# A change to a kernel

A Trainium2 kernel in raw Bass. Each change is traced through the code before it is run; then its result is given, and at the end why.

## The inputs

From the reference program:

~~~python
D_MODEL = 2048
BATCH = 1
SEQ = 512
DEPTH = 1
GRID_W = 64
CTX_LEN = 256
MLA_HEADS = 6
MLA_NOPE = 128
MLA_ROPE = 64
MLA_V = 128
MLA_Q_LORA = 512
MLA_KV_LORA = 256
ML_HEADS = 4
ML_DH = 192
ML_CHUNK = 64
ML_CONV = 3
NA_HEADS = 4
NA_DH = 128
NA_KR = 8
NA_KC = 16
D_FF = 256 * ((8 * D_MODEL // 3 + 255) // 256)
FFN_CONV = 3
ROPE_BASE = 10000.0
EPS = 1e-6
Q_BLOCK = 128
N_MOD = 6
MLA_W = MLA_HEADS * MLA_V
ML_W = ML_HEADS * ML_DH
NA_W = NA_HEADS * NA_DH
D_MIX = MLA_W + ML_W + NA_W
IN_SIZES = (MLA_Q_LORA, MLA_KV_LORA, MLA_ROPE, ML_W, ML_W, ML_W, ML_W, 2 * ML_HEADS, 2 * ML_HEADS, NA_W, NA_W, NA_W)
D_IN = sum(IN_SIZES)
IN_OFFSETS = tuple(sum(IN_SIZES[:i + 1]) for i in range(len(IN_SIZES) - 1))
kernel_name = 'hybrid_mla_mlstm_natten_convffn_dit'
_drawn_inputs = setup_inputs
def setup_inputs(seed: int = 0) -> dict:
    key = jax.random.key(seed)
    ks = jax.random.split(key, 25)
    f32 = jnp.float32
    L = DEPTH
    def nrm(i, shape, scale):
        return jax.random.normal(ks[i], shape, f32) * scale
    return {
        'x': nrm(0, (BATCH, SEQ, D_MODEL), 1.0),
        'c': nrm(1, (BATCH, D_MODEL), 1.0),
        'ctx': nrm(2, (BATCH, CTX_LEN, D_MODEL), 1.0),
        'c_ctx': nrm(3, (D_MODEL,), 1.0),
        'ada_w': nrm(4, (L, D_MODEL, N_MOD * D_MODEL), 0.5 * D_MODEL ** -0.5),
        'ada_b': nrm(5, (L, N_MOD * D_MODEL), 0.02),
        'norm1_g': 1.0 + nrm(6, (L, D_MODEL), 0.02),
        'norm2_g': 1.0 + nrm(7, (L, D_MODEL), 0.02),
        'w_in': nrm(8, (L, D_MODEL, D_IN), D_MODEL ** -0.5),
        'mla_q_norm': 1.0 + nrm(9, (L, MLA_Q_LORA), 0.02),
        'mla_kv_norm': 1.0 + nrm(10, (L, MLA_KV_LORA), 0.02),
        'mla_w_uq': nrm(11, (L, MLA_Q_LORA, MLA_HEADS * (MLA_NOPE + MLA_ROPE)), MLA_Q_LORA ** -0.5),
        'mla_w_uk': nrm(12, (L, MLA_KV_LORA, MLA_HEADS * MLA_NOPE), MLA_KV_LORA ** -0.5),
        'mla_w_uv': nrm(13, (L, MLA_KV_LORA, MLA_HEADS * MLA_V), MLA_KV_LORA ** -0.5),
        'ml_conv_w': nrm(14, (L, ML_CONV, 2 * ML_W), ML_CONV ** -0.5),
        'ml_conv_b': nrm(15, (L, 2 * ML_W), 0.02),
        'ml_i_bias': nrm(16, (L, 2, ML_HEADS), 0.1),
        'ml_f_bias': jnp.linspace(3.0, 6.0, ML_HEADS, dtype=f32) + nrm(17, (L, 2, ML_HEADS), 0.1),
        'na_rpb': nrm(18, (L, NA_HEADS, 2 * NA_KR - 1, 2 * NA_KC - 1), 0.1),
        'w_out': nrm(19, (L, D_MIX, D_MODEL), D_MIX ** -0.5),
        'ffn_w_up': nrm(20, (L, D_MODEL, 2 * D_FF), D_MODEL ** -0.5),
        'ffn_conv_w': nrm(21, (L, FFN_CONV, 2 * D_FF), FFN_CONV ** -0.5),
        'ffn_conv_b': nrm(22, (L, 2 * D_FF), 0.02),
        'ffn_w_down': nrm(23, (L, D_FF, D_MODEL), D_FF ** -0.5),
        'final_norm_g': 1.0 + nrm(24, (D_MODEL,), 0.02),
    }
def setup_inputs(seed=0):
    import zlib
    import numpy as np
    out = dict(_drawn_inputs(seed))
    spreads = {}
    factors = {'ctx': 3.367,
     'ada_b': 2.983,
     'norm1_g': 8.0,
     'norm2_g': 8.0,
     'mla_q_norm': 8.0,
     'mla_kv_norm': 8.0,
     'mla_w_uq': 3.843,
     'mla_w_uk': 4.146,
     'ml_conv_w': 2.955,
     'ml_conv_b': 64.0,
     'ml_i_bias': 28.896,
     'na_rpb': 8.0,
     'ffn_conv_b': 8.0,
     'final_norm_g': 8.212}
    for name, (base, spread) in spreads.items():
        noise = np.random.default_rng([zlib.crc32(name.encode()), seed]).standard_normal(out[name].shape)
        drawn = base * np.exp(spread * noise) if base else spread * noise
        out[name] = __import__('jax').numpy.asarray(drawn.astype(out[name].dtype))
    for name, factor in factors.items():
        out[name] = (out[name] * factor).astype(out[name].dtype)
    return out
~~~

## The kernel

This version passes the check below. Parts that the changes do not touch are left out, as marked.

~~~python
from contextlib import ExitStack
import concourse.bass as bass
from concourse import mybir
F32 = mybir.dt.float32
F32R = mybir.dt.float32r
ACT = mybir.ActivationFunctionType
ALU = mybir.AluOpType
AX_X = mybir.AxisListType.X
P = 128
DM, SEQ, CTX = 2048, 512, 256
TOK = SEQ + CTX
KT = DM // P
# ... lines 13 to 21 left out
FT = DFF // P
GROUPS = 4
GT = FT // GROUPS
# ... lines 25 to 65 left out
CONVS = [u for u, kind in enumerate(KINDS) if kind == "conv"]
VU = [u for u, kind in enumerate(KINDS) if kind == "value"]
# ... lines 68 to 76 left out
    def at(self, name, shape, offset, dt=F32):
        per = 4
        for n in shape[1:]:
            per *= n
        assert offset + per <= self.size, (name, offset, per)
        return self.nc.alloc_sbuf_tensor_at(name, shape, dt, offset=self.base + offset)
GROUND = 210688
# ... lines 84 to 88 left out
def build_program(nc, A, out):
    outer = ExitStack()
    with outer:
        def sb(name, shape, dt=F32, ctx=outer):
            return ctx.enter_context(nc.sbuf_tensor(name, shape, dt))
        def ps(name, shape, ctx):
            return ctx.enter_context(nc.psum_tensor(name, shape, F32))
# ... lines 96 to 110 left out
        ground = Arena(nc, nc.sbuf_base, GROUND)
        lat = dict(wq=ground.at("a_w_uq", [P, Q_LORA // P, MLA_H * (NOPE + ROPE)], RING_F + 14336),
                   ql=ground.at("a_q_lat", [P, Q_LORA // P, SEQ], RING_F + 6144),
                   kl=ground.at("a_kv_lat", [P, KV_LORA // P, TOK], RING_F), gq=gq, gk=gk,
                   qg=ground.at("a_q_g_times", [P, Q_LORA // P, SEQ], QG_AT), sums=ground.at("a_square_sums", [P, SEQ], SUMS_AT),
                   w_ld=sem("a_weights_loaded"), q_ld=sem("a_q_loaded"), k_ld=sem("a_kv_loaded"), qg_ok=sem("a_q_g_done"),
                   sq_ok=sem("a_square_done"), qs_ok=sem("a_q_square_summed"))
        early = dict(x_hi=ground.at("x_hi", [P, KT, SEQ], T_X, F32R), x_lo=ground.at("x_lo", [P, KT, SEQ], T_X + 32768, F32R),
                     x_raw=ground.at("x_under_low", [P, KT, SEQ], T_X + 32768),
                     raw=ground.at("f_raw0", [P, KT, P], T_W0), w_hi=ground.at("f_hi0", [P, KT, P], T_W0 + 8192, F32R),
                     w_lo=ground.at("f_lo0", [P, KT, P], T_W0 + 16384, F32R),
# ... lines 122 to 130 left out
        stage_tail(nc, A, out, ground, ps, sem, ones, eps, mod, sc_ffn, gfcol, early)
def stage_front(nc, A, sb, ps, sem, pool_sem, proj, vtok, ones, eps, mod, bias_ada, g1col, g2col, gfcol, sc_ffn, lat):
# ... lines 133 to 137 left out
    with ExitStack() as ctx:
        start = nc.sbuf_base
        hn = sb("hn", [P, 2, KT, TOK], F32R, ctx)
        hn_hi, hn_lo = hn[:, 0, :, :], hn[:, 1, :, :]
# ... lines 142 to 145 left out
        w_hi = [sb(f"i_hi{s}", [P, KT, P], F32R, ctx) for s in range(2)]
        w_lo = [sb(f"i_lo{s}", [P, KT, P], F32R, ctx) for s in range(2)]
# ... lines 148 to 156 left out
        pt = [ps(f"i_ps{s}", [P, 1024], ctx) for s in range(2)]
# ... lines 158 to 163 left out
        wf_hi = w_hi[1][:, 0:3 * NF, :].rearrange("p (s j) m -> p s j m", s=3)
        wf_lo = w_lo[1][:, 0:3 * NF, :].rearrange("p (s j) m -> p s j m", s=3)
# ... lines 166 to 218 left out
        slot_free, done, last = [], [0, 0], [None, None]
# ... lines 220 to 227 left out
        with nc.Block() as block:
# ... lines 229 to 293 left out
            def split_hi(act, u, s, i):
# ... lines 295 to 297 left out
                nc.scalar.activation(w_hi[s][:, :, :], raw[s][:, :, :], ACT.Copy).then_inc(hi_ok, 1)
# ... lines 299 to 305 left out
            def context_low(act, u):
                if width_of(u) == TOK:
# ... lines 308 to 310 left out
                    nc.scalar.activation(st[slot][:, SEQ:TOK], pt[s][:, TOK:1024], ACT.Copy).then_inc(low_ok, 1)
            def take(act, u):
# ... lines 313 to 318 left out
                if KINDS[u] == "conv":
# ... lines 320 to 322 left out
                    nc.scalar.activation(st[slot][:, 0:w], pt[s][:, 0:w], ACT.Identity, bias=cw[:, c, 3:4],
                                         scale=cw[:, c, 1:2]).then_inc(mid_ok, 1)
                elif KINDS[u] == "window":
                    nc.scalar.activation(st[slot][:, 0:SEQ].rearrange("p (b r c) -> p r b c", r=ROWS, b=QT),
                                         pt[s][:, 0:SEQ].rearrange("p (r b c) -> p r b c", r=ROWS, b=QT), ACT.Copy,
                                         scale=NA_SCALE).then_inc(ps_ok[s], 1)
                else:
                    nc.scalar.activation(st[slot][:, 0:w], pt[s][:, 0:w], ACT.Sigmoid if KINDS[u] == "gate" else ACT.Copy
# ... lines 331 to 351 left out
            def first_out(act, e, n):
# ... lines 353 to 359 left out
                if n < 2:
                    nc.scalar.activation(t[:, :], pt[n][:, 0:TOK], ACT.Copy).then_inc(ev_ok, 1)
                elif n < NFB:
                    nc.scalar.activation(t[:, 0:SEQ], px[:, n - 2, :], ACT.Copy).then_inc(half_ok, 1)
                    nc.scalar.activation(t[:, SEQ:TOK], pt[n - 2][:, TOK:1024], ACT.Copy).then_inc(ev_ok, 1)
# ... lines 365 to 369 left out
            def _(act):
# ... lines 371 to 386 left out
                for j in range(KT):
# ... lines 388 to 396 left out
                    nc.scalar.activation(hn_hi[:, j, :], x32(j), ACT.Copy).then_inc(hh, 1)
                split_hi(act, 0, 0, 0)
                act.wait_ge(tr, KT)
                for e, n in enumerate(ORDER):
# ... lines 401 to 428 left out
            def split_lo(dve, u, s):
# ... lines 430 to 432 left out
                nc.vector.tensor_tensor(w_lo[s][:, :, :], raw[s][:, :, :], w_hi[s][:, :, :].bitcast(F32),
# ... lines 434 to 445 left out
            def _(dve):
# ... lines 447 to 462 left out
                for j in range(KT):
# ... lines 464 to 474 left out
                    for n, (a, b) in enumerate(((0, SEQ), (SEQ, TOK))):
# ... lines 476 to 486 left out
                    nc.vector.tensor_tensor(hn_lo[:, j, :], x32(j), hn_hi[:, j, :].bitcast(F32),
# ... lines 488 to 491 left out
                def context(u):
                    if width_of(u) == TOK:
                        s, slot = u % 2, (u + NF) % 2
                        dve.wait_ge(low_ok, u + 1)
                        nc.vector.tensor_tensor(pt[s][:, SEQ:TOK], pt[s][:, SEQ:TOK], st[slot][:, SEQ:TOK], ALU.add).then_inc(ctx_ok, 1)
                def outer_taps(u):
# ... lines 498 to 503 left out
                    for w in (0, 2):
                        for n, (a, b) in enumerate(spans):
                            to, frm = (slice(a + 1, b), slice(a, b - 1)) if w == 0 else (slice(a, b - 1), slice(a + 1, b))
                            y = st[slot][:, to]
                            ins = nc.vector.scalar_tensor_tensor(y, pt[s][:, frm], cw[:, c, w:w + 1], y, ALU.mult, ALU.add)
                            if w == 2 and n == len(spans) - 1:
                                ins.then_inc(ps_ok[s], 1)
                            else:
                                ins.then_inc(tap_ok, 1)
                                taps += 1
                            if n == 0 and w == 2 and len(spans) == 2 or w == 0 and n == len(spans) - 1:
                                dve.wait_ge(tap_ok, taps)
                for i in range(PAIRS):
                    split_lo(dve, 2 * i + 1, 1)
                    if i < KT:
                        ada_step(dve, i, 0)
                        ada_step(dve, i, 1)
                    context(2 * i)
                    outer_taps(2 * i)
                    if i < PAIRS - 1:
                        split_lo(dve, 2 * i + 2, 0)
                    if i < KT:
                        ada_step(dve, i, 2)
                        ada_step(dve, i, 3)
                    context(2 * i + 1)
                    outer_taps(2 * i + 1)
                    if i <= KT:
                        continue
                    r = i - KT - 1
                    dve.wait_ge(turn, r + 1)
                    at = slice(r * KT // 2, (r + 1) * KT // 2)
                    nc.vector.tensor_tensor(
                        mod[:, 2 * KT:6 * KT, 0].rearrange("p (g m) -> p g m", g=4)[:, :, at],
                        px[:, 2:4, :].rearrange("p b (m g w) -> p g (b m) w", m=4, g=4)[:, :, :, 0],
                        bias_ada[:, 2 * KT:6 * KT].rearrange("p (g m) -> p g m", g=4)[:, :, at], ALU.add).then_inc(mod_ok, 1)
                dve.wait_ge(mod_ok, 2)
                nc.vector.scalar_tensor_tensor(sc_ffn[:, :], mod[:, 4 * KT:5 * KT, 0], 1.0, g2col[:, :], ALU.add,
                                               ALU.mult).then_inc(mod_ok, 1)
                dve.wait_ge(lat["sq_ok"], 1)
                for k in range(1, Q_LORA // P):
                    if k >= 2:
                        dve.wait_ge(lat["qs_ok"], k - 1)
                    nc.vector.tensor_tensor(lat["sums"][:, 0:SEQ], lat["ql"][:, 0, :] if k == 1 else lat["sums"][:, 0:SEQ],
                                            lat["ql"][:, k, :], ALU.add).then_inc(lat["qs_ok"], 1)
            def product(pe, i, s, both):
                u = 2 * i + s
                pe.wait_ge(lo_ok, u + 1)
                if isinstance(u, int) and u < 2:
                    pe.wait_ge(ev_ok, 2 * (u + 1))
                else:
                    pe.wait_ge(ps_ok[s], i)
                halves = pt[s][:, SEQ:1024].rearrange("p (a t) -> p a t", a=2)
                for k in range(KT):
                    for n, (w, x) in enumerate(((w_hi, hn_hi), (w_hi, hn_lo), (w_lo, hn_hi))):
                        flags = dict(start=(k == 0 and n == 0), stop=(k == KT - 1 and n == 2))
                        mm = nc.tensor.matmul(pt[s][:, 0:SEQ], w[s][:, k, :], x[:, k, 0:SEQ], **flags)
                        if both and n == 0:
                            mm = nc.tensor.matmul(halves, w[s][:, k, :], hn[:, :, k, SEQ:TOK], start=(k == 0), stop=False,
                                                  skip_group_check=True)
                        if both and n == 2:
                            mm = nc.tensor.matmul(pt[s][:, SEQ:TOK], w[s][:, k, :], x[:, k, SEQ:TOK], start=False,
                                                  stop=(k == KT - 1), skip_group_check=True)
                mm.then_inc(mm_ok, 1)
            def first_products(pe, k, part):
                pe.wait_ge(hl, k + 1)
                pe.wait_ge(wfl, k + 1)
                if k == 0:
                    pe.wait_ge(rt, 2)
                for e, t in tuple(enumerate(ORDER))[part]:
                    lat = pt[t][:, 0:SEQ] if t < 2 else px[:, t - 2, :]
                    for n, (w, x) in enumerate(((wf_hi, hn_hi), (wf_hi, hn_lo), (wf_lo, hn_hi))):
                        flags = dict(start=(k == 0 and n == 0), stop=(k == KT - 1 and n == 2))
                        mm = nc.tensor.matmul(lat, w[:, k % 3, t, :], x[:, k, 0:SEQ], **flags)
                        if t < NFB:
                            c = pt[t][:, SEQ:TOK] if t < 2 else pt[t - 2][:, TOK:1024]
                            flags["start"] = flags["start"] and t < 2
                            mm = nc.tensor.matmul(c, w[:, k % 3, t, :], x[:, k, SEQ:TOK], skip_group_check=True, **flags)
                    if k == KT - 1 and e < NF - 1:
                        mm.then_inc(pro_t, 1)
                if e == NF - 1:
                    mm.then_inc(pro_mm, 1)
            def ada_block(pe, j):
                if j >= 1:
                    pe.wait_ge(row_ok, j)
                    pe.wait_ge(md, 3 * j)
                for h in range(2):
                    b = 2 * j + h
                    pe.wait_ge(blk_ld[b % RING], 16 * (b // RING + 1))
                    for r in range(HB):
                        n = HB * h + r
                        q = 32 * (n % 4)
                        mm = nc.tensor.matmul(px[q:q + 32, 3, 0:2 * P], cs[:, n, :], ring[:, b % RING, r * 2 * P:(r + 1) * 2 * P],
                                              start=(n < 4), stop=(n >= KT - 4), skip_group_check=True)
                    mm.then_inc(ada_mm, 1)
            def ada_column(pe, j):
                pe.wait_ge(row_ok, j + 1)
                for n in range(2):
                    at = 2 * P + 4 * (j % 2) + 2 * n
                    mm = nc.tensor.matmul(px[:, 3, at:at + 2], st[j % 2][:, n * P:(n + 1) * P], pick2[:, :], start=True,
                                          stop=True, skip_group_check=True)
                mm.then_inc(tr, 1)
            @block.tensor
            def _(pe):
                pe.wait_ge(const, 3)
                pe.wait_ge(acc_ok, KT)
                nc.tensor.matmul(px[:, 0, :], ones[:, :], ssum[:, 0:SEQ], start=True, stop=True)
                nc.tensor.matmul(px[:, 1, 0:CTX], ones[:, :], ssum[:, SEQ:TOK], start=True, stop=True).then_inc(ss_mm, 1)
                pe.wait_ge(silu_ok, 1)
# ... lines 612 to 655 left out
                def ada_rows(r):
# ... lines 657 to 660 left out
                    for n in range(2):
                        for g in range(4):
                            a = r * 1024 + n * 512
                            mm = nc.tensor.matmul(px[32 * g:32 * g + 32, n, :], ones[:, 0:32], acc[g][:, a:a + 512],
                                                  start=True, stop=True, skip_group_check=True)
# ... lines 666 to 693 left out
def stage_mix(nc, A, sb, ps, sem, proj, vtok, mix, ones, eps, front, spent, ends, lat, early):
    rrow = nc.dram_tensor("rrow", [2 * ML_H, KEYT, SEQ], F32, kind="Internal").ap()
    with ExitStack() as ctx:
# ... lines 697 to 701 left out
        ml = dict(q=arena.at("l_q", [HALF, 2 * ML_H, SEQ], ML_AT + 40960),
# ... lines 703 to 708 left out
        na = dict(q=arena.at("n_q", [P, NA_H, SEQ], 0), k=arena.at("n_k", [P, NA_H, TOK], 8192),
# ... lines 710 to 717 left out
def stage_mla(nc, A, arena, ps, sem, proj, ones, eps, ident, rqs, rows_st, front, spent, ends, ml, lat):
# ... lines 719 to 781 left out
    with ExitStack() as c2:
# ... lines 783 to 785 left out
        with nc.Block() as block:
# ... lines 787 to 826 left out
            def _(act):
# ... lines 828 to 843 left out
                for j, (kind, n) in enumerate(JOBS):
# ... lines 845 to 967 left out
            def _(pe):
                for j, (kind, n) in enumerate(JOBS):
                    if j == 2:
                        pe.wait_ge(qs_ok, QK - 1)
                        for t in range(QT):
                            mm = nc.tensor.matmul(sum_ps[0][:, t:t + 1], sums[:, t * P:(t + 1) * P], ones[:, 0:1],
                                                  start=True, stop=True, skip_group_check=True)
# ... lines 975 to 1022 left out
def stage_heads(nc, A, arena, ps, sem, proj, vtok, mix, ident, ones, rqs, rows_st, mla, ml, na, early):
    with ExitStack() as ctx:
# ... lines 1025 to 1036 left out
        w_hi, w_lo, w_raw = early["w_hi"], early["w_lo"], early["raw"]
# ... lines 1038 to 1053 left out
        with nc.Block() as block:
# ... lines 1055 to 1126 left out
            def _(dve):
# ... lines 1128 to 1130 left out
                def after(u):
                    two.finish(dve, u)
                    if u == 11:
                        dve.wait_ge(early["hi_ok"], 1)
                        nc.vector.tensor_tensor(w_lo[:, :, :], w_raw[:, :, :], w_hi[:, :, :].bitcast(F32),
# ... lines 1136 to 1160 left out
            def _(act):
# ... lines 1162 to 1178 left out
                def after(u):
                    if u == 10:
                        act.wait_ge(early["w_ld"], 16)
                        nc.scalar.activation(w_hi[:, :, :], w_raw[:, :, :], ACT.Copy).then_inc(early["hi_ok"], 1)
# ... lines 1183 to 1192 left out
def softmax(nc, arena, at, sem, tag, heads, score, v, scale, ident, lag, s_ps, t_ps, o_ps):
# ... lines 1194 to 1201 left out
    mx, nm, rsum, rinv = (arena.at(f"{tag}_{n}", [P, UNITS], at + 96 * i) for i, n in enumerate(("max", "negmax", "sum", "inv")))
# ... lines 1203 to 1308 left out
def windows(nc, arena, at, sem, na, ident, s_ps, t_ps, o_ps):
# ... lines 1310 to 1316 left out
    nm, rsum, rinv = (arena.at(f"c_{n}", [P, UNITS], at + 28672 + 64 * i) for i, n in enumerate(("negmax", "sum", "inv")))
# ... lines 1318 to 1331 left out
    def tensor(pe, after, ready, turnable, values_loaded):
# ... lines 1333 to 1351 left out
        def values(h):
# ... lines 1353 to 1357 left out
            for n in range(LOC_T, KT_N):
                nc.tensor.matmul(o, vc[:, n - LOC_T, at], p[:, n, :], start=(n == LOC_T), stop=False, skip_group_check=True)
            for b in range(QT):
                mine = slice(b * P, (b + 1) * P)
                for n in range(LOC_T):
                    mm = nc.tensor.matmul(o[:, mine], vw[:, b, n, at], p[:, n, mine], start=False, stop=(n == LOC_T - 1),
                                          skip_group_check=True)
# ... lines 1365 to 1440 left out
def mlstm(nc, arena, sem, ml, banks, ident):
# ... lines 1442 to 1455 left out
        at = HALF_BANK * (t % 2)
# ... lines 1457 to 1486 left out
        at = 0
# ... lines 1488 to 1519 left out
        at = 0
# ... lines 1521 to 1564 left out
    def vector(dve):
        def products(n):
# ... lines 1567 to 1569 left out
            if st >= QT:
                both = ring[s][:, :].rearrange("p (d t) -> p d t", d=2)
                nc.vector.scalar_tensor_tensor(both, s_ps[n % 2].unsqueeze(1).to_broadcast([P, 2, SEQ]), ML_SCALE,
                                               both, ALU.mult, ALU.mult).then_inc(a_ok, 1)
# ... lines 1574 to 1611 left out
    def tensor(pe):
        def values(n):
# ... lines 1614 to 1616 left out
            for d in (1, 0):
                for t, at in blocks(st, d):
                    if i == 0 and h >= 1 and t % 2 == 0:
                        pe.wait_ge(pt_ok if d else hs_ok, QT * (h - 1) + t + 2)
                    mm = nc.tensor.matmul(acc(d, t), ring[s][:, at * P:(at + 1) * P], v[:, st, h, :], start=(i == 0 and t % 2 == 0),
                                          stop=(i == KEYT - 1), skip_group_check=True)
            mm.then_inc(v_ok, 1)
        for n in range(UNITS):
            if n + 2 < UNITS:
                score(pe, n + 2)
            if n == 0:
                pe.wait_ge(z_ok, 1)
            values(n)
            if n >= KEYT and n % KEYT == 1:
                turn(pe, n // KEYT - 1)
    f.load_rows, f.put, f.weights, f.finish = load_rows, put, weights, finish
    f.score, f.turn = score, turn
    f.tensor, f.vector, f.gpsimd, f.scalar = tensor, vector, gpsimd, scalar
    return f
def stage_tail(nc, A, out, ground, ps, sem, ones, eps, mod, sc_ffn, gfcol, early):
    PLAIN = 4
    PAIRS = FT - PLAIN
    HK = KT // 2
    D0 = KT + 2 * PLAIN
    ud = nc.dram_tensor("u_spill", [FT, P, SEQ], F32, kind="Internal").ap()
    hd = nc.dram_tensor("h_spill", [P, KT, SEQ], F32, kind="Internal").ap()
    with ExitStack() as ctx:
        conv = ground.at("f_conv", [P, 2 * FT, 4], 0)
        warm = ground.at("f_root_warm", [P, 1], 1408)
        c = [ground.at(f"f_c{n}", [P, SEQ], 1536 + 2048 * n) for n in range(2)]
        y = [ground.at("f_gate", [P, SEQ], 5632), ground.at("f_val", [P, SEQ], 7680)]
        u_full = [ground.at(f"f_u{n}", [P, SEQ], 9728 + 4096 * n) for n in range(2)]
        t_hi = [ground.at(f"f_t_hi{n}", [P, HK, SEQ // 2], 15872 + 16384 * n, F32R) for n in range(2)]
        t_lo = [ground.at(f"f_t_lo{n}", [P, HK, SEQ // 2], 24064 + 16384 * n, F32R) for n in range(2)]
        first_hi = [ground.at(f"f_first_hi{n}", [P, KT, P], 15872 + 16384 * n, F32R) for n in range(2)]
        first_lo = [ground.at(f"f_first_lo{n}", [P, KT, P], 24064 + 16384 * n, F32R) for n in range(2)]
        raw = [early["raw"], ground.at("f_raw1", [P, KT, P], 73344)]
        w_hi = [early["w_hi"], ground.at("f_hi1", [P, KT, P], 81536, F32R)]
        w_lo = [early["w_lo"], ground.at("f_lo1", [P, KT, P], 89728, F32R)]
        h = ground.at("h", [P, KT, SEQ], 97920)
        t3 = ground.at("f_t3", [P, HK, SEQ], 97920, F32R)
        raws = [raw, [ground.at(f"f_raw{2 + n}", [P, KT, P], 114304 + 8192 * n) for n in range(2)]]
        t4 = [ground.at(f"f_t4_{n}", [P, w, SEQ // 2], at) for n, (w, at) in enumerate(((2, 11776), (2, 208512), (4, 138880)))]
        S_buf = [ground.at(f"f_s{n}", [P, HK, P], 130688 + 4096 * n) for n in range(3)]
        down_hi = ground.at("f_down_hi", [P, GT, P], 130688, F32R)
        down_lo = ground.at("f_down_lo", [P, GT, P], 136320, F32R)
        x_hi, x_lo, x_raw = early["x_hi"], early["x_lo"], early["x_raw"]
        u_at = [[15872 + 4096 * j for j in range(8)] + [159360 + 4096 * j for j in range(3)],
                [142976 + 4096 * j for j in range(4)] + [175744 + 4096 * j for j in range(7)]]
        u_hi, u_lo, u_raw = ([[ground.at(f"f_u_{n}{b}_{j}", [P, SEQ], at + skip, kind) for j, at in enumerate(u_at[b])] for b in range(2)]
                             for n, skip, kind in (("hi", 0, F32R), ("lo", 2048, F32R), ("raw", 2048, F32)))
        ssum = c[0]
        shd = ground.at("f_shift_step", [P, HK], 1440)
        rstd = ssum[:, :]
        sq = [y[0][:, :], y[1][:, :]]
        pt = [ps(f"f_ps{s}", [P, SEQ], ctx) for s in range(2)]
        pb = [ps(f"f_late_ps{s}", [P, SEQ], ctx) for s in range(2)]
        pf = [ps(f"f_first_ps{s}", [P, SEQ], ctx) for s in range(2)]
        pn = [ps(f"f_pn{n}", [P, SEQ], ctx) for n in range(2)]
        x_ld = [sem(f"o_x_loaded{n}") for n in range(2)]
        mh_ok, ml_ok = early["mh_ok"], early["ml_ok"]
        conv_ld = sem("f_conv_loaded")
        sq_ok = sem("f_square_done")
        acc = sem("f_sum_step")
        ss_ok = sem("f_sum_ready")
        rt = sem("f_root_done")
        rs = sem("f_rstd_done")
        xn = sem("f_x_normed")
        hh = sem("f_hn_hi_done")
        hl = sem("f_hn_lo_done")
        w_ld = [early["w_ld"], sem("f_w_loaded1")]
        hi_ok, lo_ok = early["hi_ok"], early["lo_ok"]
        mm_ok = sem("f_mm_done")
        mid_ok = sem("f_conv_middle")
        left_ok = sem("f_conv_left")
        ev_ok = sem("f_psum_read")
        gate_ok = sem("f_gate_silu")
        u_ok = sem("f_u_full")
        uh_ok = sem("f_u_hi_done")
        ul_ok = sem("f_u_lo_done")
        fin = sem("f_final")
        h_st = [sem(f"f_h_stored{n}") for n in range(3)]
        u_first = [sem(f"f_u_first_loaded{n}") for n in range(3)]
        ts_ok = sem("f_form_summed")
        th_ok = sem("f_form_hi_done")
        tl_ok = sem("f_form_lo_done")
        sd_ok = sem("f_shift_step_done")
        sl = [sem(f"f_block_loaded{n}") for n in range(2)]
        bs_ok = sem("f_block_summed")
        bh_ok = sem("f_block_hi_done")
        bl_ok = sem("f_block_lo_done")
        pq_ok = sem("f_part_done")
        ra_ok = sem("f_part_copied")
        rd_ok = sem("f_part_added")
        cl_ok = sem("f_block_conv_left")
# ... lines 1712 to 1725 left out
        bank = [[pt[0], pt[1], pb[0]], [pb[1], pf[0], pf[1]]]
# ... lines 1727 to 1767 left out
        with nc.Block() as block:
# ... lines 1769 to 1773 left out
            def _(sp):
# ... lines 1775 to 1800 left out
                def load_down(g, m, s):
                    t = D0 + KT * g + m
                    load(sp, t, s, A["w_down"][bass.ds(KT * g + m, 1), :, :, :], GT)
# ... lines 1804 to 1830 left out
                sp.wait_ge(u_first[2], 16 * (GT - 8))
# ... lines 1832 to 1844 left out
            def _(pool):
# ... lines 1846 to 1848 left out
                def get_u(g, a, b, signal):
                    for j in range(a, b):
                        pool.dma_start(u_raw[g % 2][j][:, :], ud[GT * g + j, :, :]).then_inc(signal, 16)
# ... lines 1852 to 1855 left out
                kept(GT)
# ... lines 1857 to 1861 left out
                get_u(0, 8, GT, u_first[2])
                kept(2 * GT)
                pool.wait_ge(pq_ok, 7 * PAIRS)
                get_u(1, 0, GT, u_ld[1])
                for g in range(2, GROUPS):
                    kept((g + 1) * GT)
                    pool.wait_ge(mm_ok, D0 + KT * (g - 1))
                    get_u(g, 0, GT, u_ld[g % 2])
            def split_hi(act, t, s, i, kt):
# ... lines 1871 to 1873 left out
                nc.scalar.activation(w_hi[s][:, 0:kt, :], raw[s][:, 0:kt, :], ACT.Copy).then_inc(hi_ok, 1)
# ... lines 1875 to 1888 left out
            def block_high(act, i, q, par, r):
# ... lines 1890 to 1899 left out
                nc.scalar.activation(slot_of(w_hi, q), source(par, q), ACT.Copy).then_inc(bh_ok, 1)
# ... lines 1901 to 1920 left out
            def u_high(act, g, j):
                if g == 0:
                    act.wait_ge(u_first[j // 4], 16 * min(4, GT - j // 4 * 4))
                else:
                    act.wait_ge(u_ld[g % 2], 16 * GT * ((g + 1) // 2))
                nc.scalar.activation(u_hi[g % 2][j][:, :], u_raw[g % 2][j][:, :], ACT.Copy).then_inc(uh_ok, 1)
# ... lines 1927 to 1948 left out
            def middle(act, n, s):
# ... lines 1950 to 1953 left out
                nc.scalar.activation(y[s][:, :], (pt if n else pf)[s][:, :], ACT.Identity, bias=conv[:, 2 * n + s, 3:4],
                                     scale=conv[:, 2 * n + s, 1:2]).then_inc(mid_ok, 1)
            @block.scalar
            def _(act):
# ... lines 1958 to 1987 left out
                nc.scalar.activation(w_hi[0][:, :, :], raw[0][:, :, :], ACT.Copy).then_inc(hi_ok, 1)
                act.wait_ge(mm_ok, F0)
                for n in range(KT, 2 * KT):
                    high(act, n)
                    if n == KT + HK:
                        act.wait_ge(w_ld[1], 16 * (KT // 2 + 2))
                        nc.scalar.activation(w_hi[1][:, :, :], raw[1][:, :, :], ACT.Copy).then_inc(hi_ok, 1)
# ... lines 1995 to 2003 left out
                for k in range(4):
                    form_high(act, 2, k)
                split_hi(act, F0 + 5, 1, F0 // 2 + 2, KT)
                middle(act, 1, 1)
                gate(act, (ev_ok, F0 + 3))
                for k in range(4, HK):
                    form_high(act, 2, k)
                split_hi(act, F0 + 6, 0, F0 // 2 + 3, KT)
                middle(act, 2, 0)
                for k in range(HK):
                    form_high(act, 4, k)
                split_hi(act, F0 + 7, 1, F0 // 2 + 3, KT)
                middle(act, 2, 1)
                gate(act, (ev_ok, F0 + 5))
                middle(act, 3, 0)
                block_high(act, 0, 0, 0, 0)
                block_high(act, 0, 1, 0, 0)
                block_high(act, 0, 2, 0, 0)
                middle(act, 3, 1)
                block_high(act, 0, 3, 0, 0)
                for k in range(HK):
                    if k == HK // 2:
                        part_copy(act, 0, 0, 0)
                    form_high(act, 6, k)
                gate(act, (ev_ok, F0 + 7))
                block_high(act, 0, 4, 0, 0)
                part_copy(act, 0, 1, 0)
                block_high(act, 0, 5, 0, 0)
                part_copy(act, 0, 2, 0)
                block_high(act, 0, 6, 0, 0)
                def opening(i, par, r):
                    part_copy(act, i, 0, par)
                    block_high(act, i, 4, par, r)
                    part_copy(act, i, 1, par)
                    block_high(act, i, 5, par, r)
                    part_copy(act, i, 2, par)
                    block_high(act, i, 6, par, r)
                def closing(i, par, r):
                    last = isinstance(i, int) and i == PAIRS - 1
                    if not last:
                        for q in (3, 0, 1):
                            block_high(act, i + 1, q, 1 - par, r + par)
                    else:
                        act.wait_ge(w_ld[0], 16 * (D0 // 2 + 1))
                        act.wait_ge(bl_ok, 7 * PAIRS)
                        nc.scalar.activation(down_hi[:, :, :], raw[0][:, 0:GT, :], ACT.Copy).then_inc(hi_ok, 1)
                        for j in range(8):
                            u_high(act, 0, j)
                    block_middle(act, i, 0)
                    part_copy(act, i, 6, par)
                    if not last:
                        block_high(act, i + 1, 2, 1 - par, r + par)
                    else:
                        for j in range(8, GT):
                            u_high(act, 0, j)
                    block_middle(act, i, 1)
                    gate(act, (cv_ok, 2 * i + 1))
                def turn(i, par, r):
                    if not (isinstance(i, int) and i == 0):
                        opening(i, par, r)
                    closing(i, par, r)
                turns(act, turn)
                act.wait_ge(pq_ok, 7 * PAIRS)
                split_hi(act, D0 + 1, 1, D0 // 2, GT)
                for g in range(GROUPS):
                    final = g == GROUPS - 1
                    t = D0 + KT * g
                    i = t // 2
                    def down_pair(m):
                        if not (g == 0 and isinstance(m, int) and m == 0):
                            split_hi(act, t + 2 * m + 1, 1, i + m, GT)
                        if final:
                            square(act, t + 2 * m, KT + 3 + 2 * m, 2 * m, 0)
                        split_hi(act, t + 2 * m + 2, 0, i + m + 1, GT)
                        if final:
                            square(act, t + 2 * m + 1, KT + 4 + 2 * m, 2 * m + 1, 1)
                    if final:
                        down_pair(0)
                        with act.Fori(1, KT // 2 - 1) as m:
                            down_pair(m)
                    else:
                        for m in range(KT // 2):
                            down_pair(m)
                            if m >= 1:
                                for j in range(2 * m - 2, min(2 * m, GT)):
                                    u_high(act, g + 1, j)
                split_hi(act, t + KT - 1, 1, i + KT // 2 - 1, GT)
                nc.scalar.activation(warm[:, :], eps[:, :], ACT.Sqrt)
                square_half(act, KT - 2, EARLY, (read_ok, 3), 2 * KT + 1)
                square_half(act, KT - 1, EARLY, (read_ok, 4), 2 * KT + 2)
                root(act, 3, EARLY)
                square_half(act, KT - 2, LATE, (ev_ok, t + KT - 1), 2 * KT + 1)
                square_half(act, KT - 1, LATE, (ev_ok, t + KT), 2 * KT + 2)
                root(act, 4, LATE)
            def split_lo(dve, t, s, kt):
                dve.wait_ge(hi_ok, t + 1)
                if positive(t - 1):
                    dve.wait_ge(mm_ok, t - 1)
                nc.vector.tensor_tensor(w_lo[s][:, 0:kt, :], raw[s][:, 0:kt, :], w_hi[s][:, 0:kt, :].bitcast(F32),
                                        ALU.subtract).then_inc(lo_ok, 1)
            def split_lo_into(dve, t, to, frm, high):
                dve.wait_ge(hi_ok, t)
                nc.vector.tensor_tensor(to[:, :, :], frm[:, :, :], high[:, :, :].bitcast(F32), ALU.subtract).then_inc(lo_ok, 1)
            def outer(dve, n, s):
                t = F0 + 2 * n + s
                src = (pt if n else pf)[s]
# ... lines 2110 to 2130 left out
            def u_low(dve, g, j):
                dve.wait_ge(uh_ok, GT * g + j + 1)
                nc.vector.tensor_tensor(u_lo[g % 2][j][:, :], u_raw[g % 2][j][:, :], u_hi[g % 2][j][:, :].bitcast(F32), ALU.subtract
                                        ).then_inc(ul_ok, 1)
# ... lines 2135 to 2167 left out
            def block_low(dve, i, q, par):
                dve.wait_ge(bh_ok, split_by(i, q))
                nc.vector.tensor_tensor(slot_of(w_lo, q), source(par, q), slot_of(w_hi, q).bitcast(F32), ALU.subtract).then_inc(bl_ok, 1)
# ... lines 2171 to 2186 left out
            def add(dve, t, m, s, group):
                dve.wait_ge(mm_ok, t + 1)
                ht = h[:, bass.ds(m, 1), :].rearrange("p a t -> p (a t)")
                nc.vector.scalar_tensor_tensor(ht, pt[s][:, :], mod[:, bass.ds(group * KT + m, 1), 0:1].rearrange(
# ... lines 2191 to 2195 left out
            def add_half(dve, m, at, done, group, read):
                dve.wait_ge(*done)
                src = (pt if at is EARLY else pb)[m % 2]
# ... lines 2199 to 2209 left out
            def _(dve):
# ... lines 2211 to 2269 left out
                split_lo_into(dve, F0 + 3, w_lo[0], raw[0], w_hi[0])
                outer(dve, 0, 0)
                outer(dve, 0, 1)
                split_lo_into(dve, F0 + 4, w_lo[1], raw[1], w_hi[1])
# ... lines 2274 to 2289 left out
                    for k in range(4, HK):
                        form_sum(dve, q, k)
                for k in range(4, HK):
                    form_low(dve, 2, k)
                split_lo(dve, F0 + 6, 0, KT)
                outer(dve, 2, 0)
                for k in range(HK):
                    form_low(dve, 4, k)
                split_lo(dve, F0 + 7, 1, KT)
                outer(dve, 2, 1)
                times(dve, 2, 0, 1, (ev_ok, F0 + 6))
                block_sum(dve, 0, 1, 0, 0)
                outer(dve, 3, 0)
                block_sum(dve, 0, 2, 0, 0)
                block_low(dve, 0, 0, 0)
                block_low(dve, 0, 1, 0)
                block_sum(dve, 0, 5, 0, 0)
                block_low(dve, 0, 2, 0)
                outer(dve, 3, 1)
                block_low(dve, 0, 3, 0)
                for k in range(HK):
                    form_low(dve, 6, k)
                dve.wait_ge(tl_ok, 4 * HK)
                block_sum(dve, 0, 4, 0, 0)
                times(dve, 3, 1, 1, (ev_ok, F0 + 8))
                block_low(dve, 0, 4, 0)
                block_low(dve, 0, 5, 0)
                block_low(dve, 0, 6, 0)
                for q in (4, 1):
                    block_sum(dve, 1, q, 1, 0)
                def opening(i, par, r):
                    last = isinstance(i, int) and i == PAIRS - 1
                    block_low(dve, i, 4, par)
                    if not last:
                        block_sum(dve, i + 1, 4, 1 - par, r + par)
                    block_low(dve, i, 5, par)
                    if not last:
                        block_sum(dve, i + 1, 1, 1 - par, r + par)
                    block_low(dve, i, 6, par)
                def closing(i, par, r):
                    last = isinstance(i, int) and i == PAIRS - 1
                    part_add(dve, i, 3, par)
                    if not last:
                        block_low(dve, i + 1, 3, 1 - par)
                        block_sum(dve, i + 1, 2, 1 - par, r + par)
                    else:
                        split_lo_into(dve, D0 + 1, down_lo, raw[0][:, 0:GT, :], down_hi)
                        for j in range(4):
                            u_low(dve, 0, j)
                    part_add(dve, i, 4, par)
                    if not last:
                        block_low(dve, i + 1, 0, 1 - par)
                    else:
                        for j in range(4, 8):
                            u_low(dve, 0, j)
                    part_add(dve, i, 5, par)
                    if not last:
                        block_low(dve, i + 1, 1, 1 - par)
                    block_outer(dve, i, 0)
                    if not last:
                        block_low(dve, i + 1, 2, 1 - par)
                        block_sum(dve, i + 1, 5, 1 - par, r + par)
                    else:
                        for j in range(8, GT):
                            u_low(dve, 0, j)
                    block_outer(dve, i, 1)
                    times(dve, i + PLAIN, par, r + PLAIN // 2, (cv_ok, 2 * i + 2))
                def turn(i, par, r):
                    if not (isinstance(i, int) and i == 0):
                        opening(i, par, r)
                    closing(i, par, r)
                turns(dve, turn)
                split_lo(dve, D0 + 1, 1, GT)
                for g in range(GROUPS):
                    final = g == GROUPS - 1
                    t = D0 + KT * g
                    def down(m):
                        if not (g == 0 and isinstance(m, int) and m == 0):
                            split_lo(dve, t + 2 * m + 1, 1, GT)
                        add(dve, t + 2 * m, 2 * m, 0, 5)
                        if final:
                            add_square(dve, KT + 3 + 2 * m, KT + 2 + 2 * m, 0)
                        split_lo(dve, t + 2 * m + 2, 0, GT)
                        add(dve, t + 2 * m + 1, 2 * m + 1, 1, 5)
                        if final:
                            add_square(dve, KT + 4 + 2 * m, KT + 3 + 2 * m, 1)
                    if final:
                        nc.vector.memset(ssum[:, :], 0.0).then_inc(acc, 1)
                    if g == 0:
                        dve.wait_ge(h_ld[0], 16)
                    if final:
                        for m in range(2):
                            down(m)
                        with dve.Fori(2, KT // 2 - 1) as m:
                            down(m)
                    else:
                        for m in range(KT // 2):
                            if g == 0 and m == 2:
                                dve.wait_ge(h_ld[1], 16)
                            down(m)
                            if m >= 1:
                                for j in range(2 * m - 2, min(2 * m, GT)):
                                    u_low(dve, g + 1, j)
                def scaled(n):
                    k, at = item(n)[0:2]
                    nc.vector.scalar_tensor_tensor(h[:, k, at], h[:, k, at], gfcol[:, k:k + 1], rstd[:, at],
                                                   ALU.mult, ALU.mult).then_inc(fin, 1)
                split_lo(dve, t + KT - 1, 1, GT)
                add_half(dve, KT - 2, EARLY, (half_ok, 3), 5, read_ok)
                add_square_half(dve, KT - 2, EARLY, 2 * KT + 1, 2 * KT + 2)
                add_half(dve, KT - 1, EARLY, (half_ok, 4), 5, read_ok)
                add_square_half(dve, KT - 1, EARLY, 2 * KT + 2, 2 * KT + 3)
# ... lines 2402 to 2414 left out
            def product(pe, t, s, ks, v_hi, v_lo, first=False, free=None, tiles=None, loaded=None):
# ... lines 2416 to 2420 left out
                a, b = tiles or (w_hi[s], w_lo[s])
                for k in ks:
# ... lines 2423 to 2426 left out
                    for n, (m, v) in enumerate(((a, v_hi), (a, v_lo), (b, v_hi))):
                        mm = nc.tensor.matmul(pt[s][:, :], m[:, k, :], v(k, slice(0, SEQ)), start=(k == 0 and n == 0),
                                              stop=(k == len(ks) - 1 and n == 2))
                mm.then_inc(mm_ok, 1)
            def product_low_last(pe, t, ks, v_hi, v_lo, free):
# ... lines 2432 to 2434 left out
                for k in ks:
                    for n, v in enumerate((v_hi, v_lo)):
                        nc.tensor.matmul(pt[0][:, :], w_hi[0][:, k, :], v(k, at), start=(k == 0 and n == 0), stop=False)
                pe.wait_ge(lo_ok, t + 1)
                for k in ks:
                    mm = nc.tensor.matmul(pt[0][:, :], w_lo[0][:, k, :], v_hi(k, at), start=False, stop=(k == len(ks) - 1))
                mm.then_inc(mm_ok, 1)
            def half_products(pe, t, ks, v_hi, v_lo, sums):
                def one(s, at, to, done, mid=None):
                    for k in ks:
                        if mid and k == SUM_AT:
                            mid()
                        for n, (w, v) in enumerate(((w_hi, v_hi), (w_hi, v_lo), (w_lo, v_hi))):
# ... lines 2448 to 2450 left out
                for s in range(2):
                    pe.wait_ge(lo_ok, t + s + 1)
                    pe.wait_ge(ev_ok, t + s - 1)
                    one(s, EARLY, pt, half_ok)
                one(0, LATE, pb, mm_ok, sums)
                one(1, LATE, pb, mm_ok)
            def part(pe, i, q, par):
# ... lines 2458 to 2474 left out
                a, b = slot_of(w_hi, q), slot_of(w_lo, q)
                for k in range(HK):
                    high, low = form(q, k)
                    for n, (w, v) in enumerate(((a, high), (a, low), (b, high))):
                        mm = nc.tensor.matmul(to[:, 0:HALF_T], w[:, k, :], v, start=(q in (0, 1, 3) and k == 0 and n == 0),
                                              stop=(k == HK - 1 and n == 2), skip_group_check=True)
# ... lines 2481 to 2484 left out
            def first_pair(pe):
                for n in range(2 * KT):
# ... lines 2487 to 2490 left out
                    for s in range(2):
                        if n == 0:
                            pe.wait_ge(lo_ok, F0 + 1 + s)
                        for m, (w, v) in enumerate(((first_hi, x_hi), (first_hi, x_lo), (first_lo, x_hi))):
# ... lines 2495 to 2499 left out
            def _(pe):
# ... lines 2501 to 2523 left out
                ks = range(GT)
                for g in range(GROUPS):
# ... lines 2526 to 2534 left out
                    else:
                        pe.wait_ge(ul_ok, GT * (g + 1))
# ... lines 2537 to 2543 left out
def layouts(x, c, ctx, c_ctx, ada_w, ada_b, norm1_g, norm2_g, w_in, mla_q_norm, mla_kv_norm,
# ... lines 2545 to 2551 left out
    def at(col):
        if col is None:
            part = np.concatenate([w_in[0][:, O_KR:O_KR + ROPE], w_in[0][:, O_I:O_I + 4 * ML_H]], axis=1)
            return np.concatenate([part, np.zeros((DM, P - part.shape[1]), part.dtype)], axis=1)
        return w_in[0][:, col:col + P]
# ... lines 2557 to 2567 left out
    down = ffn_w_down[0].reshape(GROUPS, GT, P, KT, P).transpose(0, 3, 2, 1, 4)
    a["w_down"] = down.reshape(GROUPS * KT, P, GT, P)
# ... lines 2570 to 2581 left out
def constants():
# ... lines 2583 to 2591 left out
    for b, n in enumerate(NA_KIND):
# ... lines 2593 to 2616 left out
~~~

## The check

Each version is built for the chip and then run in the instruction-level simulator with its race detector on. The run must end, and the outputs must be finite and agree with the reference within bounds. A version can fail by a data race, a semaphore race, a deadlock, NaN or inf, wrong values, a read of memory that it has not written, or a refusal by the build. The simulator fills memory that was never written with NaN and refuses most reads of bytes that still belong to an earlier tile. The race detector takes semaphore waits and drains, with what follows from them, as order. Queue order serves between TensorE's matmuls and transposes, except in the row-tile case below; on another engine it does not order a compute instruction's write after an earlier compute instruction's read, whatever the distance. It also counts as data races, when nothing orders them, two engines on one PSUM bank and 32-partition quadrant, reads included; two matmuls from different row tiles of one tiling mode into one bank and quadrant; and two Pool instructions in which different Q7 cores both read or both write the same 16 partitions, the cores being counted from each operand's start partition. A wait on an engine's compute instruction covers its earlier compute instructions. Most reads of SBUF or PSUM bytes last written under another tensor's name are refused, padding included.

## Change 1, to the kernel above

~~~diff
--- before.py
+++ after.py
@@ -1661,7 +1661,8 @@
         down_hi = ground.at("f_down_hi", [P, GT, P], 130688, F32R)
         down_lo = ground.at("f_down_lo", [P, GT, P], 136320, F32R)
         x_hi, x_lo, x_raw = early["x_hi"], early["x_lo"], early["x_raw"]
-        u_at = [[15872 + 4096 * j for j in range(8)] + [159360 + 4096 * j for j in range(3)],
+        h_low = ground.at("h_down", [P, KT, SEQ], 15872)
+        u_at = [[97920 + 4096 * j for j in range(8)] + [159360 + 4096 * j for j in range(3)],
                 [142976 + 4096 * j for j in range(4)] + [175744 + 4096 * j for j in range(7)]]
         u_hi, u_lo, u_raw = ([[ground.at(f"f_u_{n}{b}_{j}", [P, SEQ], at + skip, kind) for j, at in enumerate(u_at[b])] for b in range(2)]
                              for n, skip, kind in (("hi", 0, F32R), ("lo", 2048, F32R), ("raw", 2048, F32)))
@@ -2047,15 +2048,12 @@
                         act.wait_ge(w_ld[0], 16 * (D0 // 2 + 1))
                         act.wait_ge(bl_ok, 7 * PAIRS)
                         nc.scalar.activation(down_hi[:, :, :], raw[0][:, 0:GT, :], ACT.Copy).then_inc(hi_ok, 1)
-                        for j in range(8):
+                        for j in range(GT):
                             u_high(act, 0, j)
                     block_middle(act, i, 0)
                     part_copy(act, i, 6, par)
                     if not last:
                         block_high(act, i + 1, 2, 1 - par, r + par)
-                    else:
-                        for j in range(8, GT):
-                            u_high(act, 0, j)
                     block_middle(act, i, 1)
                     gate(act, (cv_ok, 2 * i + 1))
                 def turn(i, par, r):
@@ -2334,24 +2332,22 @@
                         block_sum(dve, i + 1, 2, 1 - par, r + par)
                     else:
                         split_lo_into(dve, D0 + 1, down_lo, raw[0][:, 0:GT, :], down_hi)
-                        for j in range(4):
-                            u_low(dve, 0, j)
                     part_add(dve, i, 4, par)
                     if not last:
                         block_low(dve, i + 1, 0, 1 - par)
                     else:
-                        for j in range(4, 8):
+                        for j in range(4):
                             u_low(dve, 0, j)
                     part_add(dve, i, 5, par)
                     if not last:
                         block_low(dve, i + 1, 1, 1 - par)
+                    else:
+                        for j in range(4, GT):
+                            u_low(dve, 0, j)
                     block_outer(dve, i, 0)
                     if not last:
                         block_low(dve, i + 1, 2, 1 - par)
                         block_sum(dve, i + 1, 5, 1 - par, r + par)
-                    else:
-                        for j in range(8, GT):
-                            u_low(dve, 0, j)
                     block_outer(dve, i, 1)
                     times(dve, i + PLAIN, par, r + PLAIN // 2, (cv_ok, 2 * i + 2))
                 def turn(i, par, r):
~~~

### Trace

1. The diff in order.
 - Hunk 1 adds `h_low` ("h_down", [P, KT, SEQ]) at 15872 and moves the first eight entries of `u_at[0]` from `15872 + 4096 * j` to `97920 + 4096 * j`. That moves `u_hi`, `u_lo` and `u_raw` for group 0, j = 0..7.
 - Hunk 2 (Act, `closing`, last pair) runs `u_high(act, 0, j)` for all j before `block_middle(act, i, 0)`. The later j = 8.. loop goes.
 - Hunk 3 (DVE, `closing`, last pair) moves `u_low` j = 0..3 behind `part_add(dve, i, 4, par)` and j = 4.. behind `part_add(dve, i, 5, par)`. No wait or increment is added anywhere.

2. Sizes. D_FF = 256 * 22 = 5632, so FT = 44, GT = 11, KT = 16, PAIRS = 40 and D0 = 16 + 8 = 24. `h_low` takes 16 * 512 * 4 = 32768 bytes, covering 15872..48640. The new `u_at[0]` for j = 0..7 covers 97920 to 97920 + 8 * 4096 = 130688. Each slot holds `hi` in its first 2048 bytes and `lo`/`raw` in the next 2048.

3. Who else owns 97920..130688? `h = ground.at("h", [P, KT, SEQ], 97920)` is 32768 bytes, exactly the same range. `t3` is also at 97920 (HK * SEQ * 4 = 16384, ending at 114304), and `raws[1]` covers 114304..130688. So u slot j now shares bytes with h rows 2j (the `hi`) and 2j+1 (the `lo` and `raw`).

4. Does h move away to 15872? `h_low` is the only new name, and no changed line uses it. The printed `add` still says `ht = h[:, bass.ds(m, 1), :]`, and `scaled` still says `h[:, k, at]`. The left-out lines are untouched, so they cannot refer to a name created here. h therefore stays at 97920, and `h_down` is never written or read.

5. Is h alive together with u of group 0? DVE runs `if g == 0: dve.wait_ge(h_ld[0], 16)`, then `h_ld[1]` at m = 2, so h is back in SBUF by group 0. The load itself is left out, but it must fill h before these adds. PE uses group 0's u tiles for t = 24..39, which is all sixteen down products, each over `ks = range(GT)`.

6. First trip by hand. Product t = 24 reads the u tiles. `add(dve, 24, 0, 0, 5)` waits `mm_ok` 25 and then writes h row 0, bytes 97920..99968, which is `u_hi[0][0]`. Product t = 25 reads `u_hi[0][0]` for k = 0. It uses bank s = 1 and waits for its own weight split; in the printed lines nothing holds the add until t = 25 has read. DVE and PE are separate engines, and the Trainium skill's overview says they run in parallel and synchronize only through semaphores. Middle trip, m = 8 (t = 32): the add to h row 8 hits `u_hi[0][4]` while t = 33 may read it. Last rows, m = 15: `u_lo[0][7]`, after the last product, but rows 0..14 have already been struck.

7. Even earlier, the reload of h by DMA writes all 32768 bytes, while `get_u` on Pool writes `u_raw`, Act writes `u_hi` and DVE writes `u_lo` there. The printed `sp.wait_ge(u_first[2], 16 * (GT - 8))` counts only slots 8..10, which lie at 159360 onward, and does not cover Act's copies or PE's reads of slots 0..7. The other waits of that load are left out.

8. Could the u load also strike `t3` or `raws[1]`? Its unchanged gate protected 15872..48640, the `t_hi`/`t_lo` forms. The last pair has par = 1, and `raws[1]` is then a parity-1 source. The gates in `get_u`'s callers are not printed, so this is a further possible race.

9. Do the moved loops deadlock? `u_high` for j = 8..10 waits `u_first[2]` at 48. The `get_u(0, 8, GT, u_first[2])` call comes before Pool's `pq_ok` wait of 7 * PAIRS, after gates partly left out. `uh_ok` still counts in j order, so `u_low`'s `GT * g + j + 1` remains right. No cycle follows from the printed lines.

10. Weighing. The overlap of live h and live u is certain on every schedule. The unordered accesses come first: the h reload against the u writes and reads, then the DVE adds against the PE reads. A refused read under another tensor's name, or wrong values, would also follow if the race were not reported first. The forecast is a data race on SBUF 97920..130688.

Verdict before the run: it fails with a data race (chance of passing: 3 in 100).

### Result

The version failed with a data race.

~~~text
RaceCondition: Single-core race (core 0)
READ(f_t3_6398) without proper synchronization with prior op WRITE(f_u_raw0_0_6454) that updates f_u_first_loaded0 to 16, but this READ only waited on f_u_first_loaded0 >= 0 since its last clear or decrement (2 increments before that are not counted). The prior op is SDMA packets on SWDGE queue 0 (qPoolDynamic) engines 0,1,2,3,4,5,6,7,8,9,10,11,12,13,14,15 (#108 on engine 0).
Prior Instruction I-6810 :  PL DMACopy wait:S[f_part_done]>=275 out=[dt.float32@f_u_raw0_0_6454_set:[[512, 128], [1, 512]]] in=[dt.float32@u_spill_set:[[512, 128], [1, 512]]] queue=qPoolDynamic mode=Copy oob_is_err=True cce_op=AluOpType.bypass single_packet=False ant_dge_precooked=False  update:S[f_u_first_loaded0]+=16
Current Instruction I-11278 :  PE Matmult out=[dt.float32@f_late_ps1_set:[[512, 128], [1, 256]]] in=[dt.float32r@f_t3_6398_set+768:[[4096, 128], [1, 256]], dt.float32r@f_hi0_58_set+128:[[2048, 128], [1, 128]]] start_tensor_calc=False stop_tensor_calc=False tile_size=(128, 128) tile_position=(0, 0) 
~~~

## Why change 1 failed

Another version passed the same check. Against the failing version (the hunks that bear on the fault; 3 others are left out):

~~~diff
--- before.py
+++ after.py
@@ -1661,8 +1668,7 @@
         down_hi = ground.at("f_down_hi", [P, GT, P], 130688, F32R)
         down_lo = ground.at("f_down_lo", [P, GT, P], 136320, F32R)
         x_hi, x_lo, x_raw = early["x_hi"], early["x_lo"], early["x_raw"]
-        h_low = ground.at("h_down", [P, KT, SEQ], 15872)
-        u_at = [[97920 + 4096 * j for j in range(8)] + [159360 + 4096 * j for j in range(3)],
+        u_at = [[15872 + 4096 * j for j in range(8)] + [159360 + 4096 * j for j in range(3)],
                 [142976 + 4096 * j for j in range(4)] + [175744 + 4096 * j for j in range(7)]]
         u_hi, u_lo, u_raw = ([[ground.at(f"f_u_{n}{b}_{j}", [P, SEQ], at + skip, kind) for j, at in enumerate(u_at[b])] for b in range(2)]
                              for n, skip, kind in (("hi", 0, F32R), ("lo", 2048, F32R), ("raw", 2048, F32)))
~~~

The edit moves `u_at[0]` slots 0..7 to `97920 + 4096 * j`; slots 0..3 land on top of `t3`, which holds 97920..114304. `u_raw` of slot 0 starts 2048 bytes in, at 99968..102016: exactly row 1 of `t3`. The message shows that collision. PE reads `f_t3` at element offset 768 (row 1, second half of the tokens) with `f_hi0` at +128, so k = 1.

DMA I-6810 was released at `f_part_done` >= 275. There are 7 parts per pair and 40 pairs (`7 * PAIRS` = 280), so 275 = 7 * 39 + 2: five parts of the last pair may still be to come. Output `f_late_ps1`, `pb[1]`, is in `bank[1]`, which suggests the odd, last pair (likely). I-11278 had waited on `f_u_first_loaded0` >= 0 only, so nothing orders its read with the DMA's write.

In the passing kernel slot 0 lies at 15872, on `t_hi[0]`; the gate (its line left out) is likely sized for those forms, and `t3` is untouched. Restoring the `u_at` line removes the overlap and is a cure; the other three hunks are not printed, and the order of the Act and DVE loops does not bear on this pair of a DMA write and a PE read.

The rule, that a DMA write and a PE read of the same bytes must be ordered by semaphore waits and drains or what follows from them, comes from the check and message. The Trainium skill's overview calls unsynchronized concurrent access a real hazard, so a chip could feed `u` values to the matmul (not run).

The trace in hindsight. The forecast was right. Steps 2 and 3 decided it: the new slots are shown to cover `t3`, `h` and `raws[1]`. Step 10 is false in "The unordered accesses come first: the h reload": the reported pair is the `u_raw` DMA write against PE's read of `t3`. Step 8 named that buffer but ranked it "a further possible race", because the gate was left out; the message settles it, at 275 parts. Step 8's words on what the gate protected, and its `raws[1]` source, are guesses from left-out lines. Steps 5 to 7 on `h` against `u` are a second fault, not reported and not run; the passing version lacks it, since its slots 0..7 are back at 15872..48640. Step 9's deadlock doubt is not settled: the run stopped at the race.

To carry over. When a tile moves to another address, list every tile alive in the new bytes until the existing release gate, and count what that gate leaves unread; a gate sized for the old bytes need not cover the new ones.
